# A change to a kernel

A Trainium2 kernel in raw Bass. Each change is traced through the code before it is run; then its result is given, and at the end why.

## The inputs

From the reference program:

~~~python
D_MODEL = 1024
BATCH = 1
SEQ = 1024
DEPTH = 1
DEC_BATCH = 8
DEC_SEQ = 8
PAST_LEN = 8192
PAGE_SIZE = 128
BRANCH_W = D_MODEL // 2
S5_W = BRANCH_W
S5_GROUP = 16
S5_GROUPS = S5_W // S5_GROUP
S5_STATE = 64
S5_DT_MIN = 1e-3
S5_DT_MAX = 1e-1
RWKV_W = BRANCH_W
RWKV_HEAD = 64
RWKV_HEADS = RWKV_W // RWKV_HEAD
DECAY_RANK = 64
ICLR_RANK = 64
GN_EPS = 64e-5
POOL_W = BRANCH_W
POOL_WINDOWS = (2, 4, 8, 16)
POOL_GROUPS = len(POOL_WINDOWS)
POOL_GW = POOL_W // POOL_GROUPS
POOL_BUF = max(POOL_WINDOWS) - 1
N_BRANCH = 3
RWKV_SHIFT_W = 3 * RWKV_W + DECAY_RANK + ICLR_RANK
IN_SIZES = (S5_W, S5_W, RWKV_SHIFT_W, RWKV_W, POOL_W, POOL_W, N_BRANCH * D_MODEL)
IN_W = sum(IN_SIZES)
IN_SPLITS = tuple(int(o) for o in np.cumsum(IN_SIZES)[:-1])
RWKV_SPLITS = tuple(int(o) for o in np.cumsum((RWKV_W, RWKV_W, RWKV_W, DECAY_RANK)))
NORM_EPS = 1e-6
kernel_name = "hybrid_s5_rwkv7_pool_gated_decoder_step"
~~~

The reference program's inputs, by name, type and shape:

~~~text
x_prompt: float32 [1, 1024, 1024]
x_sample: float32 [8, 8, 1024]
state_s5_re: float32 [1, 8, 32, 64]
state_s5_im: float32 [1, 8, 32, 64]
state_rwkv: float32 [1, 8, 8, 64, 64]
state_shift: float32 [1, 8, 1664]
state_pool: float32 [1, 8, 15, 512]
norm_pre: float32 [1, 1024]
norm_post: float32 [1, 1024]
w_in: float32 [1, 1024, 7296]
s5_lam_re: float32 [1, 32, 64]
s5_lam_im: float32 [1, 32, 64]
s5_log_dt: float32 [1, 32]
s5_b_re: float32 [1, 32, 64, 16]
s5_b_im: float32 [1, 32, 64, 16]
s5_c_re: float32 [1, 32, 16, 64]
s5_c_im: float32 [1, 32, 16, 64]
s5_d: float32 [1, 512]
s5_w_glu: float32 [1, 512, 512]
rwkv_mu: float32 [1, 1664]
rwkv_w0: float32 [1, 512]
rwkv_w_w2: float32 [1, 64, 512]
rwkv_a0: float32 [1, 512]
rwkv_w_a2: float32 [1, 64, 512]
rwkv_k_k: float32 [1, 512]
rwkv_k_a: float32 [1, 512]
rwkv_r_k: float32 [1, 8, 64]
rwkv_gn_w: float32 [1, 512]
rwkv_gn_b: float32 [1, 512]
pool_w: float32 [1, 4, 128, 128]
pool_scale: float32 [1, 512]
w_up_s5: float32 [1, 512, 1024]
w_up_rwkv: float32 [1, 512, 1024]
w_up_pool: float32 [1, 512, 1024]
w_o: float32 [1, 1024, 1024]
~~~

## The kernel

This version passes the check below. Parts that the changes do not touch are left out, as marked.

~~~python
from contextlib import ExitStack
import numpy as np
import concourse.bass as bass
from concourse import mybir
ALU = mybir.AluOpType
ACT = mybir.ActivationFunctionType
AX = mybir.AxisListType
F32 = mybir.dt.float32
F32R = mybir.dt.float32r
P = 128
D = 1024
KT = D // P
SEQ = 1024
NB, NS = 8, 8
NT = SEQ + NB * NS
W = 512
WB = W // P
H, HD = 8, 64
C = 64
RB = 13
G, GC = 32, 16
L5 = 8
J5 = NT // L5
JP = SEQ // L5
WIN = (2, 4, 8, 16)
BUF = 15
TILES = SEQ // P
NIN = 57
B_S5X, B_S5Z, B_RW, B_RWZ, B_PLX, B_PLZ, B_GATE = 0, 4, 8, 21, 25, 29, 33
CH = [(0, 384), (384, 384), (768, 320)]
# ... lines 31 to 46 left out
class Chain:
    def __init__(self, eng, sem, base=0):
        self.eng, self.sem, self.base, self.n = eng, sem, base, 0
    def after(self, ins):
        ins.then_inc(self.sem, 1)
        self.n += 1
    def wait(self, back=0):
# ... lines 54 to 66 stand in the diff
            pool.wait_ge(made, 1)
            pool.affine_select(out=e.ident, in_=e.ident, compare_op=ALU.not_equal, fill=1.0, base=0, pattern=[[-1, P]],
                               channel_multiplier=1).then_inc(made, 1)
# ... lines 70 to 75 left out
class Setup:
    def __init__(self, nc, io, e, ctx):
        sem = lambda n: ctx.enter_context(nc.semaphore(n))
        self.io, self.e = io, e
# ... lines 80 to 86 stand in the diff
        vsrc = {"mu": io["rwkv_mu"], "w0": io["rwkv_w0"], "a0": io["rwkv_a0"], "k_k": io["rwkv_k_k"],
                "k_a": io["rwkv_k_a"], "r_k": io["rwkv_r_k"].rearrange("l h n -> l (h n)"), "gn_w": io["rwkv_gn_w"],
                "gn_b": io["rwkv_gn_b"], "pool_scale": io["pool_scale"], "s5_d": io["s5_d"]}
        for name, (at, k) in VAT.items():
            sp.dma_start(rows[at:at + k, :], vsrc[name][0].rearrange("(b p) -> b p", p=P)).then_inc(loaded, 16)
# ... lines 92 to 98 stand in the diff
            ch.wait()
            ch.after(pool.affine_select(out=out, in_=out, compare_op=op, fill=fill, base=base,
                                        pattern=pattern, channel_multiplier=mult))
        for t, v in ((e.ones_bd, 1.0), (e.lv, 0.0), (e.up_strict, 1.0), (e.up_incl, 1.0),
                     (e.pair_st, 0.0), (e.s_strict, 1.0), (e.s_incl, 1.0), (e.eye2, 0.0),
                     (e.keep_p, 1.0), (e.keep_s, 1.0), (e.seq_of, 1.0)):
            ch.after(pool.memset(t, v))
        ch.wait()
        bd = e.ones_bd.rearrange("p (q r) -> p q r", r=HD)
        select(bd, 0, [[-HD, 2], [0, HD]], 1)
        select(bd, HD - 1, [[HD, 2], [0, HD]], -1)
        for h0 in (0, C):
            select(e.eye2[h0:h0 + C, :], 0, [[-1, C]], 1, 1.0, ALU.not_equal)
            for n in range(5):
                b = 2 << n
                v = e.lv[h0:h0 + C, n, :].rearrange("p (q h r) -> p q h r", h=2, r=b)[:, :, 1, :]
                ch.wait()
# ... lines 116 to 125 stand in the diff
                select(v, off, [[NS, NB], [1, NS]], -1)
                select(v, 0, [[-NS, NB], [0, NS]], 1)
                select(v, NS - 1, [[NS, NB], [0, NS]], -1)
            select(e.seq_of[h0:h0 + C, :], 0, [[-NS, NB]], 1)
            select(e.seq_of[h0:h0 + C, :], NS - 1, [[NS, NB]], -1)
        ch.wait()
        ch.after(pool.memset(e.keep_p.rearrange("p (q r) -> p q r", r=C)[:, :, 0:1], 0.0))
        ch.after(pool.memset(e.keep_s.rearrange("p (q r) -> p q r", r=NS)[:, :, 0:1], 0.0))
        ch.wait()
    def tensor(self, pe):
        e, rows, shift, ps, ps2, loaded, flipped = self.e, self.rows, self.shift, self.ps, self.ps2, self.loaded, self.flipped
        n_loads = len(VECS) + 3
        pe.wait_ge(loaded, 16 * n_loads)
        pe.transpose(ps[:, 0:NVEC], rows[:, :], e.ident[0:NVEC, 0:NVEC]).then_inc(flipped, 1)
        for b in range(RB):
            pe.transpose(ps2[:, b * NB:(b + 1) * NB], shift[:, b * P:(b + 1) * P],
                         e.ident[0:NB, 0:NB]).then_inc(flipped, 1)
    def vector(self, dve):
        e, ps, ps2, flipped, made = self.e, self.ps, self.ps2, self.flipped, self.made
        ch = Chain(dve, made)
        dve.wait_ge(flipped, 1 + RB)
# ... lines 147 to 149 left out
        at = VAT["k_a"][0]
        ch.after(dve.tensor_scalar(e.one_minus_ka[:, :], e.vec[:, at:at + 4], -1.0, 1.0, ALU.mult, ALU.add))
        ch.wait()
def phase_norm(nc, io, e):
    with ExitStack() as ctx:
        sem = lambda n: ctx.enter_context(nc.semaphore(n))
        sb = lambda n, s, d=F32: ctx.enter_context(nc.sbuf_tensor(n, s, d))
        xt, gpre_row, x_loaded, g_loaded = e.xt, e.gpre_row, e.x_loaded, e.g_loaded
        xn = sb("xn", [P, 2, D])
        junk = sb("junk", [P, D])
        ssum, root, rstd = sb("ssum", [P, 9]), sb("root", [P, 9]), sb("rstd", [P, 9])
        ps = [ctx.enter_context(nc.psum_tensor(f"hT{i}", [P, 512], F32)) for i in range(4)]
        sq_done, root_done, rs_done, xn_done, flipped, hi_done, lo_done = [sem(n) for n in (
            "sq_done", "root_done", "rs_done", "xn_done", "h_flipped", "hi_done", "lo_done")]
        tiles = [(t * P, P if t < TILES else NB * NS) for t in range(TILES + 1)]
        setup = Setup(nc, io, e, ctx)
# ... lines 166 to 180 stand in the diff
                    at, n = tiles[t]
                    act.wait_ge(flipped, t + 1)
# ... lines 183 to 208 stand in the diff
                    at, n = tiles[t]
                    for q in range(2):
                        dve.wait_ge(hi_done, 2 * t + q + 1)
                        v = ps[2 * (t % 2) + q][:, :].rearrange("p (k t) -> p k t", k=4)[:, :, 0:n]
                        dve.tensor_tensor(e.h_lo[:, 4 * q:4 * q + 4, at:at + n], v,
                                          e.h_hi[:, 4 * q:4 * q + 4, at:at + n].bitcast(F32), ALU.subtract).then_inc(lo_done, 1)
                dve.wait_ge(g_loaded, 16)
                for t, (at, n) in enumerate(tiles):
                    dve.wait_ge(root_done, t + 1)
                    dve.reciprocal(rstd[0:n, t:t + 1], root[0:n, t:t + 1]).then_inc(rs_done, 1)
# ... lines 219 to 232 stand in the diff
                        pe.wait_ge(lo_done, 2 * (t - 1))
                    for k in range(KT):
# ... lines 235 to 244 stand in the diff
def split_mm(pe, out, whi, wlo, xhi, xlo, first, last):
    pe.matmul(out, whi, xhi, start=first, stop=False)
    pe.matmul(out, whi, xlo, start=False, stop=False)
    return pe.matmul(out, wlo, xhi, start=False, stop=last)
class S5Params:
    PARTS = (("pw", 2 * (L5 + 1) * G), ("wv", 2 * 10 * G), ("bt", 2 * G * GC), ("cst", 2 * G * GC), ("h0", 2 * NB * G), ("mag8", G))
    SIZE = sum(n for _, n in PARTS)
    def __init__(self, tile):
        at = 0
        for name, n in self.PARTS:
            v = tile[:, at:at + n]
            at += n
            if name == "pw":
                self.pw = v.rearrange("p (z s g) -> p z s g", z=2, g=G)
            elif name == "wv":
                self.wv = v.rearrange("p (z s g) -> p z s g", z=2, g=G)
            elif name == "bt":
                self.bt = v.rearrange("p (z g c) -> p z g c", z=2, c=GC)
            elif name == "cst":
                self.cst = v.rearrange("p (z g c) -> p z g c", z=2, c=GC)
            elif name == "h0":
                self.h0 = v.rearrange("p (z b g) -> p z b g", z=2, g=G)
            else:
# ... lines 268 to 277 stand in the diff
        self.crow = room_a[:, 0:at].rearrange("p (k q n) -> p k q n", k=2, q=4)
        self.braw = room_a[:, at:2 * at].rearrange("p (k g c) -> p k g c", k=2, g=G)
        self.tmp = room_b[:, 0:at]
        self.h0rows = room_b[:, at:at + 4 * P].rearrange("p (k q n) -> p k q n", k=2, q=2)
        self.lam = room_b[0:G, at + 4 * P:at + 6 * P].rearrange("p (k n) -> p k n", k=2)
        self.lam_t = room_b[:, at + 6 * P:at + 6 * P + 2 * G].rearrange("p (q g) -> p q g", q=2)
        self.small = {n: room_c[:, k * G:(k + 1) * G] for k, n in enumerate((
            "dt", "ldt", "mag", "m2", "th", "k", "r", "sh", "si", "co", "ar", "ai", "den", "u1", "u2", "u3", "cor", "coi"))}
        self.kint = sb("par_kint", [P, G], mybir.dt.int32)[:, :]
        self.loaded, self.flipped, self.taken, self.angle, self.sines, self.chain, self.made = [sem("par_" + n) for n in (
            "loaded", "flipped", "taken", "angle", "sines", "chain", "made")]
    def sync(self, sp):
        io = self.io
        def ld(dst, src):
            sp.dma_start(dst, src).then_inc(self.loaded, 16)
        for half in range(2):
            hs = slice(HD * half, HD * half + HD)
            ld(self.lam[:, 0, hs], io["s5_lam_re"][0])
            ld(self.lam[:, 1, hs], io["s5_lam_im"][0])
            for k in range(2):
                re = half == k
                ld(self.braw[hs, k], io["s5_b_re" if re else "s5_b_im"][0].rearrange("g n c -> n g c"))
                ld(self.crow[:, k, :, hs], io["s5_c_re" if re else "s5_c_im"][0].rearrange("g c n -> (g c) n").rearrange("(q p) n -> p q n", p=P))
                ld(self.h0rows[:, k, :, hs], io["state_s5_re" if re else "state_s5_im"][0].rearrange("b g n -> (b g) n").rearrange("(q p) n -> p q n", p=P))
        ld(self.small["ldt"], io["s5_log_dt"].to_broadcast((P, G)))
# ... lines 303 to 317 left out
    def vector_take(self, dve):
        v = self.v
        dve.wait_ge(self.flipped, 1)
        dve.tensor_copy(self.lam_t.rearrange("p q g -> p (q g)"), self.ps[0][:, 0:2 * G]).then_inc(self.taken, 1)
        for z in range(2):
            dve.tensor_copy(v.cst[:, z].rearrange("p g c -> p (g c)"), self.c_ps[z][:, :]).then_inc(self.taken, 1)
        dve.tensor_copy(v.h0, self.ps[1][:, :].rearrange("p (k b g) -> p k b g", k=2, g=G)).then_inc(self.taken, 1)
    def vector(self, dve):
        ch = Chain(dve, self.chain)
        tt, ts = dve.tensor_tensor, dve.tensor_scalar
        dt, ldt, mag, m2, th, kf, r1, sh, si, co, ar, ai, den, u1, u2, u3, cor, coi = self.small.values()
        v, kint, tmp, L = self.v, self.kint, self.tmp, L5
# ... lines 330 to 406 left out
        for dst, (x, y, o) in ((cor, (lr, li, ALU.add)), (coi, (li, lr, ALU.subtract))):
# ... lines 408 to 411 left out
            op(tt(dst, u3, den, ALU.mult))
        op(ts(braw[0:HD, 1], braw[0:HD, 1], -1.0, None, ALU.mult))
        gb = lambda x: x.rearrange("p (g o) -> p g o", o=1).to_broadcast((P, G, GC))
        ta, tb = (tmp[:, k * 512:(k + 1) * 512].rearrange("p (g c) -> p g c", g=G) for k in range(2))
        for z, o in enumerate((ALU.add, ALU.subtract)):
# ... lines 417 to 422 left out
GB = G // WB
SUBS = [(0, 3), (3, 6), (6, 8)]
# ... lines 425 to 445 stand in the diff
        ebuf = ebuf_flat[:, :].rearrange("p (g s c) -> p g s c", g=GB, s=L)
        kt = ebuf_flat[0:GC, :].rearrange("p (g n) -> p g n", g=GB)
        rtmp = sb("rot_tmp", [P, 2, GB, JP // 2])
        u5, hprev, ycut = sb("s5_u", [P, GB, J5]), sb("s5_hprev", [P, GB, J5]), sb("s5_ycut", [P, GB, J5])
        xs, fin = sb("s5_x_sample", [P, G, NB]), sb("s5_fin", [P, G])
        ta_flat, t_b = sb("s5_ta", [P, 3 * 3 * JP]), sb("s5_tb", [P, 2, 3, JP])
        t_a = ta_flat[:, :].rearrange("p (n g j) -> p n g j", n=3, g=3)
        snew, fa, fb = (ta_flat[:, n * NB * G:(n + 1) * NB * G].rearrange("p (b g) -> p b g", g=G) for n in range(3))
        tq_all = sb("t5_tmp", [P, 3 * GB * GC])
        perm = sb("s5_perm", [P, P])
        skip, skip_diag = sb("s5_skip", [GC, G]), sb("s5_skip_diag", [GC, GB, GC])
        fin_rows, s_rows = sb("s5_fin_rows", [G, P]), sb("s5_s_rows", [P, 2, P])
        (etab, dtab_made, eflip, es_sb, es2_sb, kmm, k_sb, skip_loaded, skip_in, toep_zeroed, toep_loaded, u5_loaded, rot_made, permd,
         x_mm, x_used, scan, back, i_mm, hz, hdone, y_mm, y_sb, y_st, fins, finflip, fin_sb, out_st, chain, ptab) = [sem("s5_" + n) for n in (
# ... lines 460 to 462 left out
        gb = lambda x, m: x.rearrange("p (g o) -> p g o", o=1).to_broadcast((P, GB, m))
        def groups(b):
            return slice(GB * b, GB * b + GB)
        def sub(b, k):
            a, z = SUBS[k]
            return slice(a, z), z - a, 3 * b + k
        with nc.Block() as block:
# ... lines 470 to 476 stand in the diff
                        sp.dma_start(e.scratch[blocks[n]], out[:, n % R, :]).then_inc(stored[n % R], 16)
                def load_u5(b):
                    sp.wait_ge(stored[b % R], 16 * (b // R + 1))
                    if b:
                        sp.wait_ge(y_mm, 3 * b)
                    for s in range(L):
                        sp.dma_start(u5[GC * s:GC * s + GC, :, :], e.u5_scr.rearrange("(q c) b s j -> s c b q j", c=GC)[s][:, b]).then_inc(u5_loaded, 16)
                def load_toep(b):
                    sp.wait_ge(skip_in, 2 * (b + 1))
                    sp.wait_ge(toep_zeroed, 1)
                    for s in range(L):
                        sp.dma_start(toep[GC * s:GC * s + GC, :, GC * s:P], kt[:, :, 0:P - GC * s]).then_inc(toep_loaded, 16)
                def store_y(b):
# ... lines 490 to 496 stand in the diff
                        sp.wait_ge(lo_done, n - R + 1)
                        load_w(sp, io, e, n)
                    if n == len(blocks) + R - 1:
                        sp.wait_ge(fin_sb, 2)
                        for z, name in enumerate(("re", "im")):
# ... lines 502 to 504 left out
                    if n >= R:
                        store(n - R)
# ... lines 507 to 514 left out
                sp.wait_ge(y_st, 16 * WB * L)
                sp.wait_ge(out_st, 64)
            @block.gpsimd
            def _(pool):
                ch = Chain(pool, ptab)
                for r in range(R):
                    pool.memset(out[:, r, 0:1], 0.0).then_inc(zero, 1)
# ... lines 522 to 548 left out
                def rotate_back(b):
                    for k in range(len(SUBS)):
                        gr, n, at = sub(b, k)
                        pool.wait_ge(scan, GB * b + gr.stop)
# ... lines 553 to 555 left out
                for n in range(R, len(blocks) + 2):
                    if n < len(blocks) + AHEAD:
                        pool.wait_ge(hi_done, n + 1)
                        pool.tensor_tensor(wlo[n % R], wst[n % R], whi[n % R].bitcast(F32), ALU.subtract).then_inc(lo_done, 1)
# ... lines 560 to 568 left out
                pool.wait_ge(lo_done, len(blocks) + AHEAD)
            @block.vector
            def _(dve):
# ... lines 572 to 588 left out
                def tables(b):
                    gr = groups(b)
                    if b:
                        dve.wait_ge(toep_loaded, 16 * L * b)
# ... lines 593 to 600 left out
                    tt(skip_diag[:, :, :], e.ident[0:GC, 0:GC].rearrange("p (o c) -> p o c", o=1).to_broadcast((GC, GB, GC)),
                       skip[:, gr].rearrange("p (g o) -> p g o", o=1).to_broadcast((GC, GB, GC)), ALU.mult).then_inc(skip_in, 1)
                    dve.memset(hprev[:, :, 0:1], 0.0).then_inc(hz, 1)
                    dve.tensor_copy(hprev[:, :, JP:J5].rearrange("p g b -> p b g"), v.h0[:, 0, :, gr]).then_inc(hz, 1)
# ... lines 605 to 620 left out
                def forward(b, k):
# ... lines 622 to 634 left out
                    dve.wait_ge(scan, GB * b + gr.stop)
# ... lines 636 to 642 left out
                ab = [v.pw[:, z, L:L + 1, :].to_broadcast((P, NB, G)) for z in range(2)]
# ... lines 644 to 649 left out
                ch.wait()
                dve.sem_inc(fins, 2)
# ... lines 652 to 665 stand in the diff
                    if h:
                        pe.wait_ge(es_sb, 2 * b + 1)
# ... lines 668 to 673 left out
                def kernels(b, h):
# ... lines 675 to 679 left out
                    for g in range(4):
                        mm = pe.matmul(Q[4][0:GC, g * P:(g + 1) * P], v.bt[:, 0, GB * b + 4 * h + g, :],
                                       dtab[:, 4 * h + g, 0:L, :].rearrange("p t c -> p (t c)"), start=True, stop=True)
                    mm.then_inc(kmm, 1)
                def inputs(b, k):
                    gr, n, at = sub(b, k)
                    if k == 0:
                        pe.wait_ge(u5_loaded, 16 * L * (b + 1))
# ... lines 688 to 696 left out
                def turn(b, k):
# ... lines 698 to 700 left out
                    pe.wait_ge(scan, GB * b + gr.stop)
                    if at:
                        pe.wait_ge(hdone, at)
                    pe.matmul(Q[2][:, 0:n * JP], perm[:, :], gsc[:, gr, :].rearrange("p g j -> p (g j)"), start=True, stop=True).then_inc(i_mm, 1)
                def outputs(b, k):
                    gr, n, at = sub(b, k)
                    if k == 0:
                        pe.wait_ge(toep_loaded, 16 * L * (b + 1))
# ... lines 709 to 712 left out
                    for q, g in enumerate(range(gr.start, gr.stop)):
                        o = Q[3][:, q * J5:(q + 1) * J5]
                        pe.matmul(o, toep[:, g, :], u5[:, g, :], start=True, stop=False)
                        mm = pe.matmul(o, dtab[:, g, 1:L + 1, :].rearrange("p t c -> p (t c)"), hprev[:, g, :], start=False, stop=True)
# ... lines 717 to 728 left out
                def final_states():
                    pe.wait_ge(fins, 2)
                    pe.transpose(Q[0][0:G, 0:P], fin[:, :], e.ident).then_inc(finflip, 1)
# ... lines 732 to 742 stand in the diff
            @block.scalar
            def _(act):
                def split(n):
# ... lines 746 to 761 stand in the diff
                    if h == 0 and b:
                        act.wait_ge(x_mm, 3 * b)
                    act.activation(es[:, 0, r, :], Q[4][:, :].rearrange("p (g n) -> p g n", g=4), ACT.Copy).then_inc(es_sb, 1)
                    act.wait_ge(es_sb, 2 * b + h + 1)
                    act.activation(es[:, 1, r, 0:HD], es[:, 0, r, HD:P], ACT.Copy, scale=-1.0).then_inc(es2_sb, 1)
                    act.activation(es[:, 1, r, HD:P], es[:, 0, r, 0:HD], ACT.Copy).then_inc(es2_sb, 1)
                def take_kernels(b, h):
                    act.wait_ge(kmm, 2 * b + h + 1)
                    act.activation(kt[:, 4 * h:4 * h + 4, :], Q[4][0:GC, :].rearrange("p (g n) -> p g n", g=4), ACT.Copy).then_inc(k_sb, 1)
                def take_y(b, k):
                    gr, n, at = sub(b, k)
                    if k == 0 and b:
                        act.wait_ge(y_st, 16 * L * b)
                    act.wait_ge(y_mm, at + 1)
                    act.activation(ycut[:, gr, :], Q[3][:, 0:n * J5].rearrange("p (g j) -> p g j", g=n), ACT.Copy).then_inc(y_sb, 1)
                def s5(b, at):
                    if at in (3, 4):
                        take_es(b, at - 3)
                    if at in (5, 6):
                        take_kernels(b, at - 5)
# ... lines 782 to 799 stand in the diff
BEFORE = {"turn": 5, "A": 8, "T": 10, "X0": 12, "XT0": 14, "X1": 16, "XT1": 18, "X2": 20, "XT2": 22, "X3": 24, "XT3": 26,
          "X4": 28, "XT4": 28, "Z0": 30, "W0": 30, "S0": 32, "Z1": 33, "W1": 33, "S1": 35, "O": 36, "lora": 37, "ssq": 40,
# ... lines 802 to 805 left out
N_PIECES = N_FILL * 3 * PIECES
# ... lines 807 to 809 left out
def pieces(i, stage_name):
    at = HEAD["end"] + i * BEFORE["end"]
    if i < TILES:
# ... lines 813 to 820 left out
XB, TXB, XTB = (1, 2), (3, 5), (4, 0)
class Tile:
    def __init__(self, e, i, prompt):
        self.i, self.prompt = i, prompt
        self.T = P if prompt else NB * NS
        self.halves = (0, 1) if prompt else (0,)
        self.turned = slice(0, P) if prompt else slice(C, P)
        self.levels = 5 if prompt else 2
        self.strict = e.up_strict if prompt else e.s_strict
        self.incl = e.up_incl if prompt else e.s_incl
        self.keep = e.keep_p if prompt else e.keep_s
        self.step = C if prompt else NS
    def fv(self, t):
        return t[:, 0:4 * self.T].rearrange("p (b t) -> p b t", b=4)
def phase_rwkv(nc, io, e):
    with ExitStack() as ctx:
        sem = lambda n: nc.alloc_semaphore(name=n)
        sb = lambda n, s, d=F32: ctx.enter_context(nc.sbuf_tensor(n, s, d))
        wst, whi, wlo, stage = e.fw, e.fw_hi, e.fw_lo, sb("f_out", [P, 3, CH[0][1]])
        fps = [ctx.enter_context(nc.psum_tensor(f"f_ps{i}", [P, 512], F32)) for i in range(2)]
        fw_loaded = [sem(f"fw_loaded{i}") for i in range(2)]
        f_stored = [sem(f"f_stored{i}") for i in range(3)]
        fw_hi, fw_lo, f_mm, f_free = sem("fw_hi"), sem("fw_lo"), sem("f_mm"), sem("f_bank_free")
        tiles = ExitStack()
        sb = lambda n, s, d=F32: tiles.enter_context(nc.sbuf_tensor(n, s, d))
# ... lines 846 to 863 left out
        gsq, on = kf.rearrange("p (h k) -> p h k", h=H), xm
# ... lines 865 to 873 left out
        sb = lambda n, s, d=F32: ctx.enter_context(nc.sbuf_tensor(n, s, d))
# ... lines 875 to 888 left out
        with nc.sbuf_tensor("prompt_rows", [P, 2 * W], F32) as rows2:
# ... lines 890 to 896 left out
        (y5_loaded, w5_loaded, z5_loaded, gelu, u_made, out5, hi5, lo5, r_prod, r_hi, r_lo, gated, summed, m_hi, m_lo,
         t_loaded, flip_old, flip, tails, taken, stored, p_ready, p_chain, p_mm, p_out, p_hi, p_lo) = [sem("e_" + n) for n in (
             "y5_loaded", "w5_loaded", "z5_loaded", "gelu", "u_made", "out5", "hi5", "lo5", "r_prod", "r_hi", "r_lo", "gated", "summed",
             "m_hi", "m_lo", "t_loaded", "flip_old", "flip", "tails", "taken", "stored", "p_ready", "p_chain", "p_mm", "p_out", "p_hi", "p_lo")]
        yz_loaded = [sem(f"e_yz_loaded{i}") for i in range(2)]
        g_loaded = [sem(f"e_g_loaded{i}") for i in range(3)]
        ux_loaded = [sem(f"e_ux_loaded{i}") for i in range(2)]
# ... lines 904 to 906 left out
        Q = [ctx.enter_context(nc.psum_tensor(f"q{i}", [P, 512], F32)) for i in range(6)]
        ev = {n: sem("r_" + n) for n in (
# ... lines 909 to 914 left out
        def vb(name, T, blocks=None):
# ... lines 916 to 932 left out
        with nc.Block() as block:
            @block.sync
            def _(sp):
                def load_w(g):
                    if g >= 2:
                        sp.wait_ge(fw_lo, g - 1)
                    if g >= N_FILL:
                        br, m0 = divmod(2 * (g - N_FILL), KT)
                        for j in range(2):
                            sp.dma_start(wst[:, g % 2, WB * j:WB * j + WB], io[UP_WEIGHTS[br]][0].rearrange("(k p) (m n) -> m p k n", p=P, n=P)[m0 + j]).then_inc(fw_loaded[g % 2], 16)
                        return
                    b = FILL_BLOCKS[g]
                    sp.dma_start(wst[:, g % 2], io["w_in"][0, :, b * P:(b + 1) * P].rearrange("(k p) m -> p k m", p=P)).then_inc(fw_loaded[g % 2], 16)
                def load_raw(i):
                    if i:
                        sp.wait_ge(ev["pm"], i)
                    src = e.scratch[B_RW:B_RW + RB].rearrange("b p t -> p b t")
                    if i < TILES:
                        sp.dma_start(raw[:, :, :], src[:, :, i * P:i * P + P + 1]).then_inc(ev["raw_loaded"], 16)
# ... lines 952 to 1018 left out
            def _(pool):
                def lo(g):
                    pool.wait_ge(fw_hi, g + 1)
                    pool.tensor_tensor(wlo[:, g % 2], wst[:, g % 2], whi[:, g % 2].bitcast(F32), ALU.subtract).then_inc(fw_lo, 1)
# ... lines 1023 to 1068 left out
            def _(act):
                def hi(g):
                    act.wait_ge(fw_loaded[g % 2], w_count(g))
                    act.activation(whi[:, g % 2], wst[:, g % 2], ACT.Copy).then_inc(fw_hi, 1)
                act.sem_inc(fw_hi, AHEAD)
                act.sem_inc(f_free, 2)
                done = [0]
# ... lines 1076 to 1238 left out
                def take(q):
                    if q == 0:
                        act.activation(st_rows, Q[3][0:HD, :].rearrange("v (h k) -> v h k", k=HD), ACT.Copy).then_inc(taken, 1)
                    elif q < 5:
                        r = (q - 1) * 4
                        n = min(4, RB - r) * P
                        act.activation(shift_rows[:, r * P:r * P + n], Q[(4, 5, 3, 4)[q - 1]][0:1 + NB, 0:n], ACT.Copy).then_inc(taken, 1)
                    elif q == 5:
                        act.activation(rows_p, Q[5][0:BUF, :], ACT.Copy).then_inc(taken, 1)
                    else:
                        act.activation(rows_s[:, :], Q[3][0:NB * BUF, :], ACT.Copy).then_inc(taken, 1)
# ... lines 1250 to 1295 left out
            def _(dve):
# ... lines 1297 to 1363 left out
                def body(t):
# ... lines 1365 to 1387 left out
                    for n, (dst, m) in enumerate(((ak, t.strict), (rk, t.incl), (rb, t.incl)), 1):
                        to = rows
                        if n == 3 and not t.prompt:
                            dst, to = rk, slice(T, P)
# ... lines 1392 to 1521 left out
                def level(g, l):
                    d, lo = 1 << l, (2 << l) - 1
                    src, ssrc = (ux[:, g % 2], usx[:, g]) if l == 0 else (sums[:, (l - 1) % 2], ssums[:, (l - 1) % 2])
                    dst, sdst = sums[:, l % 2], ssums[:, l % 2]
# ... lines 1526 to 1532 left out
                def pool_block(g):
                    w, src, ssrc = WIN[g], sums[:, g % 2], ssums[:, g % 2]
# ... lines 1535 to 1639 left out
            def _(pe):
# ... lines 1641 to 1673 left out
                def fill_to(count):
                    while issued[0] < count:
                        u, part = divmod(issued[0], PIECES)
# ... lines 1677 to 1760 left out
                def body(t):
# ... lines 1762 to 1805 left out
                    for n in range(t.levels):
# ... lines 1807 to 1831 left out
                        for q in range(2):
# ... lines 1833 to 1835 left out
                            for h in range(4 * q, 4 * q + 4):
# ... lines 1837 to 1839 left out
                                for c in t.halves:
                                    xt = quad(XTB[q], 1 - c, 1 - c, (h % 4) * C, xm, tt_, h, **one)
# ... lines 1842 to 1992 left out
def phase_out(nc, io, e):
    with ExitStack() as ctx:
        sem = lambda n: ctx.enter_context(nc.semaphore(n))
        sb = lambda n, s, d=F32: ctx.enter_context(nc.sbuf_tensor(n, s, d))
        wst = sb("wo", [P, 2, D])
        whi, wlo = sb("wo_hi", [P, KT, D], F32R), sb("wo_lo", [P, KT, D], F32R)
        gpost = sb("gpost_row", [P, D])
        xt, yt = sb("x_res", [P, 2, D]), sb("y_out_tile", [P, 2, D])
        junk = sb("out_junk", [P, 512])
        ss, s1, root, rstd = sb("o_ss", [P, 2, 9]), sb("o_s1", [P, 9]), sb("o_root", [P, 9]), sb("o_rstd", [P, 9])
        ps = [ctx.enter_context(nc.psum_tensor(f"out_ps{i}", [P, 512], F32)) for i in range(8)]
        w_loaded = [sem(f"wo_loaded{i}") for i in range(2)]
        x_loaded = [sem(f"xr_loaded{i}") for i in range(2)]
        y_stored = [sem(f"yo_stored{i}") for i in range(2)]
        g_loaded, w_hi, w_lo, mm_done, sq, s1_done, root_done, rs, normed, summed = [sem("o_" + n) for n in (
            "g_loaded", "w_hi", "w_lo", "mm", "sq", "s1_done", "root_done", "rs", "normed", "summed")]
        tiles = [(t * P, P if t < TILES else NB * NS) for t in range(TILES + 1)]
        with nc.Block() as block:
            @block.sync
            def _(sp):
# ... lines 2013 to 2015 left out
                def load_x(t):
                    n = tiles[t][1]
                    sp.dma_start(xt[0:n, t % 2], rows("x_prompt" if t < TILES else "x_sample", t, n)).then_inc(x_loaded[t % 2], 16)
                for k in range(KT):
                    if k >= 2:
                        sp.wait_ge(w_lo, k - 1)
                    sp.dma_start(wst[:, k % 2], io["w_o"][0, k * P:(k + 1) * P, :]).then_inc(w_loaded[k % 2], 16)
                sp.dma_start(gpost[:, :], io["norm_post"].to_broadcast((P, D))).then_inc(g_loaded, 16)
                load_x(0)
                load_x(1)
                for t, (at, n) in enumerate(tiles):
                    sp.wait_ge(summed, t + 1)
                    sp.dma_start(rows("y_prompt" if t < TILES else "y_sample", t, n), yt[0:n, t % 2]).then_inc(y_stored[t % 2], 16)
# ... lines 2029 to 2033 left out
            def _(pool):
                for k in range(KT):
                    pool.wait_ge(w_hi, k + 1)
                    pool.tensor_tensor(wlo[:, k], wst[:, k % 2], whi[:, k].bitcast(F32), ALU.subtract).then_inc(w_lo, 1)
            @block.tensor
            def _(pe):
                def products(t, k):
# ... lines 2041 to 2045 left out
                    if k == KT - 1:
                        mm.then_inc(mm_done, 1)
                for k in range(KT):
                    pe.wait_ge(w_lo, k + 1)
# ... lines 2050 to 2056 left out
            def _(act):
                for k in range(KT):
                    act.wait_ge(w_loaded[k % 2], 16 * (k // 2 + 1))
                    act.activation(whi[:, k], wst[:, k % 2], ACT.Copy).then_inc(w_hi, 1)
                for t, (at, n) in enumerate(tiles):
                    act.wait_ge(mm_done, t + 1)
                    for h in range(2):
                        if t or h:
                            act.wait_ge(sq, 2 * t + h)
                        act.activation(junk[0:n, :], ps[2 * (t % 4) + h][0:n, :], ACT.Square, accum_out=ss[0:n, h, t:t + 1]).then_inc(sq, 1)
                    act.wait_ge(s1_done, t + 1)
                    act.activation(root[0:n, t:t + 1], s1[0:n, t:t + 1], ACT.Sqrt, scale=1.0 / D, bias=e.eps[0:n, 0:1]).then_inc(root_done, 1)
            @block.vector
            def _(dve):
                dve.wait_ge(g_loaded, 16)
                for t, (at, n) in enumerate(tiles):
# ... lines 2073 to 2075 left out
                    dve.reciprocal(rstd[0:n, t:t + 1], root[0:n, t:t + 1]).then_inc(rs, 1)
# ... lines 2077 to 2083 left out
                    dve.wait_ge(x_loaded[t % 2], 16 * (t // 2 + 1))
                    dve.wait_ge(normed, 2 * t + 2)
                    dve.tensor_tensor(yt[0:n, t % 2], yt[0:n, t % 2], xt[0:n, t % 2], ALU.add).then_inc(summed, 1)
def build(nc, io, outs):
# ... lines 2088 to 2094 left out
    with ExitStack() as ctx:
        sb = lambda n, s, d=F32: ctx.enter_context(nc.sbuf_tensor(n, s, d))
# ... lines 2097 to 2100 left out
        with ExitStack() as rctx:
# ... lines 2102 to 2114 left out
            e.shiftT = sb("shiftT", [P, RB, NB])[:, :, :]
            e.lora_w = sb("lora_w", [P, W])
            with nc.sbuf_tensor("early", [P, 2 * KT, NT], F32) as e.early:
                pass
            e.h_hi = sb("h_hi", [P, KT, NT], F32R)
            e.h_lo = sb("h_lo", [P, KT, NT], F32R)
            fctx = ExitStack()
            e.fw, e.fw_hi, e.fw_lo = (fctx.enter_context(nc.sbuf_tensor(n, [P, 2, KT, P], d)) for n, d in (
                ("fw", F32), ("fw_hi", F32R), ("fw_lo", F32R)))
            with ExitStack() as pctx:
                sbp = lambda n, s, d=F32: pctx.enter_context(nc.sbuf_tensor(n, s, d))
# ... lines 2126 to 2136 stand in the diff
                    phase_project(nc, io, e)
            with nc.sbuf_tensor("merged_hi", [P, KT, NT], F32R, side="right") as e.m_hi:
# ... lines 2139 to 2142 left out
            with nc.sbuf_tensor("merged_hi_kept", [P, KT, NT], F32R, side="right"):
# ... lines 2144 to 2195 left out
def kernel(**inputs):
# ... lines 2197 to 2201 left out
    arrays, io, outs = {}, {}, {}
    for name in _INS:
        a = _np.ascontiguousarray(inputs[name])
        arrays[f"in_{name}_dram"] = a
        io[name] = nc.dram_tensor(f"in_{name}_dram", a.shape, _mybir.dt.from_np(a.dtype), kind="ExternalInput").ap()
# ... lines 2207 to 2211 left out
~~~

## The check

Each version is built for the chip and then run in the instruction-level simulator with its race detector on. The run must end, and the outputs must be finite and agree with the reference within bounds. A version can fail by a data race, a semaphore race, a deadlock, NaN or inf, wrong values, a read of memory that it has not written, or a refusal by the build. The simulator fills memory that was never written with NaN and refuses most reads of bytes that still belong to an earlier tile.

## Change 1, to the kernel above

~~~diff
--- before.py
+++ after.py
@@ -54,13 +54,16 @@
         self.eng.wait_ge(self.sem, self.base + (self.n - back))
 class Env:
     pass
+XR = 5
 def phase_start(nc, io, e):
     with nc.semaphore("ident_made") as made, nc.semaphore("eps_made") as eps, nc.Block() as block:
         @block.sync
         def _(sp):
-            for t in range(3):
+            for t in range(XR):
                 sp.dma_start(e.xt[:, t, :], io["x_prompt"][0, t * P:(t + 1) * P, :]).then_inc(e.x_loaded[t], 16)
-            sp.dma_start(e.gpre_row[:, :], io["norm_pre"].to_broadcast((P, D))).then_inc(e.g_loaded, 16)
+                if t == 2:
+                    sp.dma_start(e.gpre_row[:, :], io["norm_pre"].to_broadcast((P, D))).then_inc(e.g_loaded, 16)
+            load_w(sp, io, e, 0)
         @block.gpsimd
         def _(pool):
             pool.memset(e.ident, 0.0).then_inc(made, 1)
@@ -80,7 +83,7 @@
         self.rows = ctx.enter_context(nc.sbuf_tensor("vec_rows", [NVEC, P], F32))
         self.shift = ctx.enter_context(nc.sbuf_tensor("shift_rows", [NB, RB * P], F32))
         self.ps = ctx.enter_context(nc.psum_tensor("setup_ps", [P, 512], F32))
-        self.ps2 = ctx.enter_context(nc.psum_tensor("setup_ps2", [P, 512], F32))
+        self.ps2 = self.ps[:, HD:HD + RB * NB]
         self.loaded, self.masks, self.flipped, self.made = sem("setup_loaded"), sem("setup_masks"), sem("setup_flipped"), sem("setup_made")
     def sync(self, sp):
         io, e, rows, shift, loaded = self.io, self.e, self.rows, self.shift, self.loaded
@@ -92,7 +95,7 @@
         sp.dma_start(shift[:, :], io["state_shift"][0]).then_inc(loaded, 16)
         sp.dma_start(e.lora_w[0:64, :], io["rwkv_w_w2"][0]).then_inc(loaded, 16)
         sp.dma_start(e.lora_w[64:128, :], io["rwkv_w_a2"][0]).then_inc(loaded, 16)
-    def gpsimd(self, pool):
+    def gpsimd(self, pool, lo):
         e, masks = self.e, self.masks
         ch = Chain(pool, masks)
         def select(out, base, pattern, mult, fill=0.0, op=ALU.is_ge):
@@ -116,10 +119,14 @@
                 ch.after(pool.memset(v, 1.0))
                 select(v, 0, [[-2 * b, C // (2 * b)], [0, b]], 1)
                 select(v, b - 1, [[2 * b, C // (2 * b)], [0, b]], -1)
+        ch.wait()
+        lo(0)
         for h0 in (0, C):
             select(e.up_strict[h0:h0 + C, :], -1, [[1, C]], -1)
             select(e.up_incl[h0:h0 + C, :], 0, [[1, C]], -1)
             select(e.pair_st[h0:h0 + C, :].rearrange("p (q h) -> p q h", h=2)[:, :, 1], 0, [[-2, C // 2]], 1, -1.0, ALU.not_equal)
+        ch.wait()
+        lo(1)
         for h0 in (0, C):
             for m, off in ((e.s_strict, -1), (e.s_incl, 0)):
                 v = m[h0:h0 + C, :].rearrange("p (q r) -> p q r", r=NS)
@@ -166,15 +173,15 @@
         with nc.Block() as block:
             @block.sync
             def _(sp):
-                for t, (at, n) in list(enumerate(tiles))[3:]:
-                    sp.wait_ge(xn_done, t - 2)
-                    sp.wait_ge(sq_done, t - 2)
+                for t, (at, n) in list(enumerate(tiles))[XR:]:
+                    sp.wait_ge(xn_done, t - XR + 1)
+                    sp.wait_ge(sq_done, t - XR + 1)
                     src = io["x_prompt"][0, at:at + n, :] if t < TILES else io["x_sample"].rearrange("b t d -> (b t) d")
-                    sp.dma_start(xt[0:n, t % 3, :], src).then_inc(x_loaded[t % 3], 16)
-                    if t == 4:
-                        for r in range(RW):
-                            load_w(sp, io, e, r)
+                    sp.dma_start(xt[0:n, t % XR, :], src).then_inc(x_loaded[t % XR], 16)
+                    if t < XR + 2:
+                        load_w(sp, io, e, t - XR + 1)
                 setup.sync(sp)
+                e.par.sync(sp)
             @block.scalar
             def _(act):
                 def hi(t):
@@ -183,26 +190,38 @@
                     for q in range(2):
                         v = ps[2 * (t % 2) + q][:, :].rearrange("p (k t) -> p k t", k=4)[:, :, 0:n]
                         act.activation(e.h_hi[:, 4 * q:4 * q + 4, at:at + n], v, ACT.Copy).then_inc(hi_done, 1)
+                def split(r):
+                    act.wait_ge(e.w_loaded[r], 16)
+                    act.activation(e.whi[r], e.wst[r], ACT.Copy).then_inc(e.w_hi, 1)
+                def take(u):
+                    act.wait_ge(e.p_mm, u + 1)
+                    act.activation(chunked(e.proj_out[:, u, 1:1 + NT], 0, CH[0][1]), by_time(e.proj_ps[u][:, 0:CH[0][1]]), ACT.Copy).then_inc(e.p_ev, 1)
                 for t, (at, n) in enumerate(tiles):
-                    act.wait_ge(x_loaded[t % 3], 16 * (t // 3 + 1))
+                    act.wait_ge(x_loaded[t % XR], 16 * (t // XR + 1))
                     if t:
                         act.wait_ge(sq_done, t)
-                    act.activation(junk[0:n, :], xt[0:n, t % 3, :], ACT.Square, accum_out=ssum[0:n, t:t + 1]).then_inc(sq_done, 1)
+                    act.activation(junk[0:n, :], xt[0:n, t % XR, :], ACT.Square, accum_out=ssum[0:n, t:t + 1]).then_inc(sq_done, 1)
                     act.wait_ge(sq_done, t + 1)
                     act.activation(root[0:n, t:t + 1], ssum[0:n, t:t + 1], ACT.Sqrt, scale=1.0 / D, bias=e.eps[0:n, 0:1]).then_inc(root_done, 1)
-                    if t:
-                        hi(t - 1)
-                    if t >= 6:
-                        r = t - 6
-                        act.wait_ge(e.w_loaded[r], 16)
-                        act.activation(e.whi[r], e.wst[r], ACT.Copy).then_inc(e.w_hi, 1)
-                hi(len(tiles) - 1)
+                    if t == 3:
+                        split(0)
+                    if t >= 2:
+                        hi(t - 2)
+                    if t in (5, 6):
+                        split(t - 4)
+                take(0)
+                hi(TILES - 1)
+                hi(TILES)
+                take(1)
+                take(2)
             @block.gpsimd
             def _(pool):
-                setup.gpsimd(pool)
-                for r in range(RW):
+                def lo(r):
                     pool.wait_ge(e.w_hi, r + 1)
                     pool.tensor_tensor(e.wlo[r], e.wst[r], e.whi[r].bitcast(F32), ALU.subtract).then_inc(e.w_lo, 1)
+                    pool.wait_ge(e.w_lo, r + 1)
+                setup.gpsimd(pool, lo)
+                lo(2)
             @block.vector
             def _(dve):
                 def lo(t):
@@ -219,14 +238,26 @@
                     dve.wait_ge(rs_done, t + 1)
                     if t >= 2:
                         dve.wait_ge(flipped, t - 1)
-                    dve.scalar_tensor_tensor(out=xn[0:n, t % 2, :], in0=xt[0:n, t % 3, :], scalar=rstd[0:n, t:t + 1],
+                    dve.scalar_tensor_tensor(out=xn[0:n, t % 2, :], in0=xt[0:n, t % XR, :], scalar=rstd[0:n, t:t + 1],
                                              in1=gpre_row[0:n, :], op0=ALU.mult, op1=ALU.mult).then_inc(xn_done, 1)
-                    if t:
-                        lo(t - 1)
-                lo(len(tiles) - 1)
+                    if t >= 2:
+                        lo(t - 2)
+                lo(TILES - 1)
+                lo(TILES)
                 setup.vector(dve)
             @block.tensor
             def _(pe):
+                def first_unit(piece):
+                    u, part = divmod(piece, PIECES)
+                    if part == 0:
+                        pe.wait_ge(lo_done, 2 * 3)
+                        pe.wait_ge(e.w_lo, u + 1)
+                    w = CH[0][1]
+                    for k in range(2 * part, 2 * part + 2):
+                        mm = split_mm(pe, e.proj_ps[u][:, 0:w], e.whi[u][:, k], e.wlo[u][:, k], e.h_hi[:, k, 0:w], e.h_lo[:, k, 0:w], k == 0, k == KT - 1)
+                    if part == PIECES - 1:
+                        mm.then_inc(e.p_mm, 1)
+                done = 0
                 for t, (at, n) in enumerate(tiles):
                     pe.wait_ge(xn_done, t + 1)
                     if t >= 2:
@@ -235,10 +266,20 @@
                         mm = pe.transpose(ps[2 * (t % 2) + k // 4][:, (k % 4) * P:(k % 4) * P + n],
                                           xn[0:n, t % 2, k * P:(k + 1) * P], e.ident[0:n, 0:n])
                     mm.then_inc(flipped, 1)
+                    for piece in range(done, UNITS_AFTER[t]):
+                        first_unit(piece)
+                    done = UNITS_AFTER[t]
                 setup.tensor(pe)
 FIRST_BLOCKS = [B_S5X + b for b in range(4)] + [B_RW + b for b in range(RB)] + [B_PLX + b for b in range(4)]
 RW = 3
 AHEAD = 2
+UNITS_AFTER = (0, 0, 0, 0, 1, 3, 5, 7, 12)
+UNITS = [(n, 0) for n in range(RW)] + [(n, c) for n in range(RW) for c in (1, 2)] + [(n, c) for n in range(RW, len(FIRST_BLOCKS)) for c in range(3)]
+LAST_UNIT = [max(u for u, (m, c) in enumerate(UNITS) if m == n) for n in range(len(FIRST_BLOCKS))]
+def chunked(row, at, w):
+    return row.rearrange("p (s j) -> p s j", s=L5)[:, :, at // L5:(at + w) // L5]
+def by_time(ps):
+    return ps.rearrange("p (j s) -> p s j", s=L5)
 def load_w(sp, io, e, n):
     b = (FIRST_BLOCKS + FILL_BLOCKS[:AHEAD])[n]
     sp.dma_start(e.wst[n % RW], io["w_in"][0, :, b * P:(b + 1) * P].rearrange("(k p) m -> p k m", p=P)).then_inc(e.w_loaded[n % RW], 16)
@@ -268,10 +309,10 @@
                 self.mag8 = v
 class MakeParams:
     LOADS = 17
-    def __init__(self, nc, io, ctx, ps, c_ps, room_a, room_b, room_c):
+    def __init__(self, nc, io, ctx, room_a, room_b, room_c):
         sem = lambda n: ctx.enter_context(nc.semaphore(n))
         sb = lambda n, s, d=F32: ctx.enter_context(nc.sbuf_tensor(n, s, d))
-        self.io, self.ps, self.c_ps = io, ps, c_ps
+        self.io = io
         self.tile = sb("par_tile", [P, S5Params.SIZE])
         self.v = S5Params(self.tile)
         at = 2 * G * GC
@@ -425,21 +466,21 @@
 def phase_project(nc, io, e):
     blocks, R = FIRST_BLOCKS, RW
     n_it, L = len(blocks) // R, L5
-    units = 3 * len(blocks)
+    units = len(UNITS)
     with ExitStack() as ctx:
         sem = lambda n: nc.alloc_semaphore(name=n)
         sb = lambda n, s, d=F32: ctx.enter_context(nc.sbuf_tensor(n, s, d))
         wst, whi, wlo, w_loaded, hi_done, lo_done = e.wst, e.whi, e.wlo, e.w_loaded, e.w_hi, e.w_lo
-        out = sb("proj_out", [P, R, NT + 1])
-        ps = [ctx.enter_context(nc.psum_tensor(f"proj_ps{i}", [P, 512], F32)) for i in range(R)]
+        out, ps = e.proj_out, e.proj_ps
         Q = [ctx.enter_context(nc.psum_tensor(f"s5_ps{i}", [P, 512], F32)) for i in range(5)]
         stored = [sem(f"p_stored{i}") for i in range(R)]
-        mm_done, ev_done, zero = [sem(n) for n in ("p_mm", "p_ev", "p_zero")]
-        es_flat, rot_flat, gsc_flat = sb("s5_es", [P, 2 * GB * P]), sb("s5_rot", [P, 2 * GB * JP]), sb("s5_scan", [P, GB * JP])
+        mm_done, ev_done, zero = e.p_mm, e.p_ev, sem("p_zero")
+        es_flat, rot_flat, gsc_flat = e.s5_rooms
         es = es_flat[:, :].rearrange("p (z g n) -> p z g n", z=2, g=GB)
         rot = rot_flat[:, :].rearrange("p (z g j) -> p z g j", z=2, g=GB)
         gsc = gsc_flat[:, :].rearrange("p (g j) -> p g j", g=GB)
-        par = MakeParams(nc, io, ctx, Q[0:2], Q[2:4], es_flat, rot_flat, gsc_flat)
+        par = e.par
+        par.ps, par.c_ps = Q[0:2], Q[2:4]
         v = par.v
         dtab, toep = sb("s5_dtab", [P, GB, L + 1, GC]), sb("s5_toep", [P, GB, P])
         ebuf_flat = sb("s5_ebuf", [P, GB * L * GC])
@@ -470,7 +511,7 @@
             @block.sync
             def _(sp):
                 def store(n):
-                    sp.wait_ge(ev_done, 3 * (n + 1))
+                    sp.wait_ge(ev_done, LAST_UNIT[n] + 1)
                     if n < WB:
                         sp.dma_start(e.u5_scr[:, n], out[:, n % R, 1:1 + NT].rearrange("p (s j) -> p s j", s=L)).then_inc(stored[n % R], 16)
                     else:
@@ -490,7 +531,6 @@
                     sp.wait_ge(y_sb, 3 * (b + 1))
                     for t in range(L):
                         sp.dma_start(e.y5_scr.rearrange("(q c) b t j -> t c b q j", c=GC)[t][:, b], ycut[GC * t:GC * t + GC, :, :]).then_inc(y_st, 16)
-                par.sync(sp)
                 sp.dma_start(skip[:, :], io["s5_d"][0].rearrange("(g c) -> c g", c=GC), allow_slow_non_contiguous=True).then_inc(skip_loaded, 16)
                 for n in range(len(blocks) + R):
                     if R <= n < len(blocks) + AHEAD:
@@ -652,14 +692,13 @@
             @block.tensor
             def _(pe):
                 def project(u):
-                    n, c = divmod(u, 3)
+                    n, c = UNITS[u]
                     at, w = CH[c]
                     if c == 0:
                         pe.wait_ge(lo_done, n + 1)
-                    if u >= R:
-                        pe.wait_ge(ev_done, u - 2)
+                    pe.wait_ge(ev_done, u - 2)
                     for k in range(KT):
-                        mm = split_mm(pe, ps[c][:, 0:w], whi[n % R][:, k], wlo[n % R][:, k], e.h_hi[:, k, at:at + w],
+                        mm = split_mm(pe, ps[u % R][:, 0:w], whi[n % R][:, k], wlo[n % R][:, k], e.h_hi[:, k, at:at + w],
                                       e.h_lo[:, k, at:at + w], k == 0, k == KT - 1)
                     mm.then_inc(mm_done, 1)
                 def flip(b, h):
@@ -732,11 +771,11 @@
                     for q in range(2):
                         mm = pe.transpose(Q[1][:, q * P:(q + 1) * P], snew[:, 4 * q:4 * q + 4, :].rearrange("p b g -> p (b g)"), e.ident)
                     mm.then_inc(finflip, 1)
-                for u in range(units):
+                for u in range(R, units):
                     if u == units - 1:
                         final_states()
                     project(u)
-                    if u == 1:
+                    if u == R:
                         par.tensor(pe, e)
                     if u >= FIRST_S5:
                         s5(*divmod(u - FIRST_S5, PER_BATCH))
@@ -746,16 +785,15 @@
                     act.wait_ge(w_loaded[n % R], 16 * (n // R + 1))
                     act.activation(whi[n % R], wst[n % R], ACT.Copy).then_inc(hi_done, 1)
                 def take(u):
-                    n, c = divmod(u, 3)
+                    n, c = UNITS[u]
                     at, w = CH[c]
-                    if c == 0 and n >= R:
+                    if c == 0:
                         act.wait_ge(stored[n % R], 16 * (n // R))
                     act.wait_ge(mm_done, u + 1)
                     if n < WB:
-                        dst = out[:, n % R, 1:1 + NT].rearrange("p (s j) -> p s j", s=L)[:, :, at // L:(at + w) // L]
-                        act.activation(dst, ps[c][:, 0:w].rearrange("p (j s) -> p s j", s=L), ACT.Copy).then_inc(ev_done, 1)
+                        act.activation(chunked(out[:, n % R, 1:1 + NT], at, w), by_time(ps[u % R][:, 0:w]), ACT.Copy).then_inc(ev_done, 1)
                     else:
-                        act.activation(out[:, n % R, 1 + at:1 + at + w], ps[c][:, 0:w], ACT.Copy).then_inc(ev_done, 1)
+                        act.activation(out[:, n % R, 1 + at:1 + at + w], ps[u % R][:, 0:w], ACT.Copy).then_inc(ev_done, 1)
                 def take_es(b, h):
                     r = slice(4 * h, 4 * h + 4)
                     act.wait_ge(eflip, 2 * b + h + 1)
@@ -782,18 +820,18 @@
                     if at in (9, 10, 11):
                         take_y(b, at - 9)
                 act.wait_ge(zero, R)
-                for u in range(units):
+                for u in range(R, units):
                     if u == units - 1:
                         act.wait_ge(finflip, 2)
                         act.activation(fin_rows[:, :], Q[0][0:G, 0:P], ACT.Copy).then_inc(fin_sb, 1)
                         act.activation(s_rows[:, :, :], Q[1][:, 0:2 * P].rearrange("p (q n) -> p q n", q=2), ACT.Copy).then_inc(fin_sb, 1)
                     take(u)
-                    if u == 9:
+                    if u == 6:
                         par.scalar(act)
                     if u >= FIRST_S5:
                         s5(*divmod(u - FIRST_S5, PER_BATCH))
-                    if u % 3 == 2 and u // 3 + R < len(blocks) + AHEAD:
-                        split(u // 3 + R)
+                    if u in LAST_UNIT and LAST_UNIT.index(u) + R < len(blocks) + AHEAD:
+                        split(LAST_UNIT.index(u) + R)
 FILL_BLOCKS = ([B_S5Z + b for b in range(4)] + [B_RWZ + b for b in range(4)] + [B_PLZ + b for b in range(4)]
                + [B_GATE + b for b in range(24)])
 PIECES = 4
@@ -2126,11 +2164,16 @@
                 semp = lambda n: pctx.enter_context(nc.semaphore(n))
                 e.wst, e.whi, e.wlo = ([x[:, 0], x[:, 1], sbp(n, [P, KT, P], d)[:, :, :]] for x, n, d in (
                     (e.fw, "w3", F32), (e.fw_hi, "w3_hi", F32R), (e.fw_lo, "w3_lo", F32R)))
+                e.proj_out = sbp("proj_out", [P, RW, NT + 1])
+                e.s5_rooms = [sbp(n, [P, k]) for n, k in (("s5_es", 2 * GB * P), ("s5_rot", 2 * GB * JP), ("s5_scan", GB * JP))]
+                e.par = MakeParams(nc, io, pctx, *e.s5_rooms)
+                e.proj_ps = [pctx.enter_context(nc.psum_tensor(f"proj_ps{i}", [P, 512], F32)) for i in range(RW)]
+                e.p_mm, e.p_ev = semp("p_mm"), semp("p_ev")
                 e.w_loaded, e.w_hi, e.w_lo = [semp(f"pw_loaded{i}") for i in range(RW)], semp("pw_hi"), semp("pw_lo")
                 with ExitStack() as nctx:
                     e.xt, e.gpre_row = (nctx.enter_context(nc.sbuf_tensor(n, s, F32, side="right")) for n, s in (
-                        ("xt", [P, 3, D]), ("gpre_row", [P, D])))
-                    e.x_loaded, e.g_loaded = [semp(f"x_loaded{i}") for i in range(3)], semp("g_loaded")
+                        ("xt", [P, XR, D]), ("gpre_row", [P, D])))
+                    e.x_loaded, e.g_loaded = [semp(f"x_loaded{i}") for i in range(XR)], semp("g_loaded")
                     phase_start(nc, io, e)
                     phase_norm(nc, io, e)
                 with nc.cleanup_on_exit():
~~~

### Trace

1. Hunks in order.
- `phase_start`: `xt` ring becomes XR = 5, `gpre_row` loads after t = 2, and `load_w(…, 0)` fills `e.wst[0]`.
- `Setup`: `ps2` becomes columns 64 to 167 of `setup_ps`. `gpsimd` takes a callback `lo`, called for 0 and 1 between mask groups.
- Norm sync: ring waits on XR, `load_w` 1 and 2 at t = 5 and 6, `e.par.sync` last.
- Norm scalar: `split`, `take`, `hi` delayed by one tile.
- Norm gpsimd and vector: `lo` moved and delayed.
- Norm tensor: `first_unit` pieces into `e.proj_ps[u]`.
- Module level: `UNITS_AFTER`, `UNITS`, `LAST_UNIT`, `chunked`, `by_time`.
- `MakeParams`: no PSUM arguments, built in `build`.
- `phase_project`: units run from R with bank `u % R`; stores and splits follow `LAST_UNIT`; `par.tensor` at u = 3 and `par.scalar` at u = 6.
- `build`: `proj_out`, three rooms, `par`, three PSUM banks and two semaphores move to `pctx`.

2. Is the x ring safe? The load of t = 5 into slot 0 waits `xn_done` and `sq_done` ≥ 1, so both readers of tile 0 have finished. t = 8 into slot 3 waits for 4, covering tile 3. The reader waits `x_loaded[t % XR]` ≥ `16 * (t // XR + 1)`: 16 for t = 4, 32 for t = 5. Each semaphore has at most one load in flight, because the second load waits for the consumer of the first. This closes.

3. Are the early weights loaded and split in order? Block 0 comes from `phase_start`; `if t < XR + 2` with t = 5 gives block 1 and with t = 6 block 2. ACT's `split(0)` runs at t = 3, and `split(t - 4)` at 5 and 6 gives 1 and 2. Each waits its own `w_loaded[r]` ≥ 16. Pool's `lo(r)` waits `w_hi` ≥ r + 1 and then its own `w_lo`. The `ch.wait()` before each call and inside the next `select` keeps the mask chain intact. Only ACT raises `w_hi` and only Pool raises `w_lo`, so each count names one operation.

4. Does the delayed hi/lo pipeline stall? PE at tile t needs `xn_done` ≥ t + 1 and, from t = 2, `lo_done` ≥ 2(t − 1).
- t = 2: DVE makes xn(2) after `flipped` ≥ 1, then `lo(0)`, which waits for ACT's `hi(0)`. ACT issues that after the square and root of tile 2, without needing tile 2's transpose.
- t = 5: `hi(3)` needs `flipped` ≥ 4, from PE's tile 3. `lo(3)` gives `lo_done` 8, which is what PE's tile 5 waits for.
- t = 8: `hi(6)` and `lo(6)` give 14, matching the wait. Tiles 7 and 8 then follow on both engines.
xn(t) overwrites `xn[t % 2]` only after `flipped` ≥ t − 1. PSUM pair t % 2 is rewritten only after `lo(t - 2)`, itself after `hi(t - 2)`. No cycle appears.

5. Do the pieces read finished data? With PIECES = 4, `UNITS_AFTER` gives piece 0 after t = 4, pieces 1 and 2 after t = 5, 3 and 4 after t = 6, 5 and 6 after t = 7, and 7 to 11 after t = 8: twelve pieces, three units. Each unit reads columns 0 to 383, tiles 0 to 2, and part 0 waits `lo_done` ≥ 6, exactly those three tiles. `lo_done` follows `hi_done`, so `h_hi` is covered too. `w_lo` ≥ u + 1 covers both weight halves. The ks are 2·part and 2·part + 1, so start is set at k = 0 and stop at k = 7.
Does an intervening transpose disturb an open group? The Trainium skill's PSUM page limits a start's clearing to its own bank and quadrants. The transposes use the four `hT` banks and the units use `proj_ps`, so the partial sums survive.

6. Could the units deadlock against ACT? `take(0)` waits `p_mm` ≥ 1, raised at piece 3 after tile 6. Piece 4 waits `w_lo` ≥ 2, needing `split(1)` from ACT's t = 5 and Pool's second mask group; neither waits for PE past tile 3. ACT blocked in `take(0)` holds back `hi(7)`, but PE needs only `lo(6)` for tile 8, and `hi(6)` precedes `take(0)`. Unit 2 waits `w_lo` ≥ 3, from `split(2)` and Pool's last `lo(2)`. `take(1)` and `take(2)` come after `hi(8)`. There is no loop.

7. Shape of the early take: `chunked` on 1088 elements gives [P, 8, 136] sliced 0:48, and `by_time` on 384 gives [P, 8, 48]. Blocks 0 to 2 are all below WB, so this layout matches the later `take`. ACT reads one `proj_ps` bank while PE writes another.

8. Is the shared setup bank full or colliding? NVEC is defined in unseen lines; by the names in `vsrc`, mu takes 13 rows and nine others take 4 each, 49 in all, below HD = 64. The `ps2` columns end at 168. All fourteen fp32 transposes precede DVE's wait `1 + RB`, so no read overlaps a write. A start clears bits, not data, so earlier columns stay. The DVE copy lines are left out; slicing an access pattern works as slicing the tensor did if they index it.

9. PSUM count: norm holds 3 + 4 + 1 = 8 banks; project holds 3 + 5 = 8. Both fit exactly.

10. SBUF in norm, bytes per partition. h_hi and h_lo 69632; fw trio 24576; w3 trio 12288; proj_out 13068; rooms 8192 + 8192 + 4096; par_tile 3808·4 = 15232; kint 128; xt 20480; gpre 4096; xn 8192; junk 4096; statistics 108; setup rows 512 + 6656. The sum is 199544. The limit is about 208 KiB, leaving about 13,300 for constants. It likely fits with a few KiB over, but it cannot be proved here.

11. Are the parameter loads safe a phase earlier? The rooms are in `pctx`, apart from `xn` and the right-side `xt`. LOADS is 17: 8 per half plus one. Nothing in norm touches the rooms. Consumers' waits in `par.tensor` lie in unseen, unchanged lines, and `par.ps` and `par.c_ps` are set before use.

12. Project order. `UNITS` gives 3:(0,1), 4:(0,2), 5:(1,1), 6:(1,2), 7:(2,1), 8:(2,2), 9:(3,0), then 3n + c. `LAST_UNIT` is 4, 6, 8, 11, up to 62.
- u = 3 uses bank 0 and waits `ev_done` ≥ 1, meaning `take(0)` done. u = 30 waits 28, covering take(27) on the same bank. u = 62 waits 60, covering take(59).
- `store(0)` waits 5, meaning takes 0 to 4. `take(9)` waits `stored[0]` ≥ 16 before overwriting slot 0.
- `split(3)` after take(4) overwrites `whi[0]` once units 0, 3 and 4 are finished; Pool's `wlo[0]` follows it. Unit 9 waits `lo_done` ≥ 4.
- Sync loads block 4 after `store(0)` is issued, needing ev 5, while `split(4)` follows take(6). Block 5 needs ev 7, and `split(5)` follows take(8).
No wait looks forward. Unit 3 has no weight wait, but `w_lo` reached 3 in norm and the block boundary separates them.

13. Do `par.tensor` at u = 3 and `par.scalar` at u = 6 hold? PE flips after project(3), needing only take(0). ACT at u = 6 may wait for DVE, whose inputs come from that flip, earlier in PE's queue. The bodies are left out, but their relative order is kept.

14. Weighing: every new wait has its producer earlier, and banks and slots balance. The riskiest new access is PE reading `e.h_hi` and `e.h_lo` inside norm, closed by `pe.wait_ge(lo_done, 2 * 3)`. The residual doubt is the SBUF total with its unseen constants. The forecast is a pass.

Verdict before the run: it passes the check (chance of passing: 84 in 100).

### Result

The version passed the check. It also gave the right result on a Trainium2 chip.

## Why change 1 passed

A near version failed with a data race:

~~~text
RaceCondition: Serialization hazard (Pool instruction with Q7 core 0 reading SBUF partitions 64-79 then Pool instruction with Q7 core 4 reading SBUF partitions 64-79): the earlier instruction is Pool instruction #52 and engine Pool is only synchronized with Pool instructions through #51 when the current instruction issues; two Q7 cores both reading, or both writing, the same 16 SBUF partitions at the same time can corrupt data and hang the Pool engine (seen on trn2 hardware). Make the Pool engine wait for the earlier instruction's completion before it issues the current one.
Earlier instruction:
[cut]
~~~

From that version to this one:

~~~diff
--- before.py
+++ after.py
@@ -120,4 +120,5 @@
                 select(v, 0, [[-2 * b, C // (2 * b)], [0, b]], 1)
                 select(v, b - 1, [[2 * b, C // (2 * b)], [0, b]], -1)
+        ch.wait()
         lo(0)
         for h0 in (0, C):
@@ -125,4 +126,5 @@
             select(e.up_incl[h0:h0 + C, :], 0, [[1, C]], -1)
             select(e.pair_st[h0:h0 + C, :].rearrange("p (q h) -> p q h", h=2)[:, :, 1], 0, [[-2, C // 2]], 1, -1.0, ALU.not_equal)
+        ch.wait()
         lo(1)
         for h0 in (0, C):
@@ -218,4 +220,5 @@
                     pool.wait_ge(e.w_hi, r + 1)
                     pool.tensor_tensor(e.wlo[r], e.wst[r], e.whi[r].bitcast(F32), ALU.subtract).then_inc(e.w_lo, 1)
+                    pool.wait_ge(e.w_lo, r + 1)
                 setup.gpsimd(pool, lo)
                 lo(2)
~~~

The easiest place to break was the weight subtraction inserted into the Pool mask chain. `select` waits before its own `affine_select`, not after. The last select of each group before `lo` works on `h0 = C`, partitions 64 to 127, so core 0 takes 64-79. `lo(r)` then runs a `tensor_tensor` over 128 partitions, where core 4 takes 64-79. The added `ch.wait()` before `lo(0)` and before `lo(1)` completes that select first.

The near version lacked these waits. Its message shows core 0 reading 64-79, then core 4 reading 64-79, synchronized only through #51. The pair is likely the last select before `lo(0)` and the subtraction, since the instructions are not printed.

The third hunk, `pool.wait_ge(e.w_lo, r + 1)`, makes Pool wait for the subtraction itself before the next selects; here the first of those has `h0 = 0`, partition 0 like the subtraction, so it does not form the message's pair with it. That hunk is not run separately.

The rule that two cores must not both read, or both write, the same 16 partitions at once comes from the message. The Trainium skill's GPSIMD page adds that consecutive Pool instructions are no barrier between cores. The version also gave the right result on a chip.

The trace in hindsight. Step 3 decided it only partly. It saw the waits and credited them with keeping "the mask chain intact", but never compared the start partitions, 64 against 0, so the cross-core hazard was missed. Step 14 named a different access as riskiest.

Step 11 is loosely worded where it says "Nothing in norm touches the rooms". The loads it asks about, in `e.par.sync(sp)`, run in `phase_norm` and write `lam`, `braw`, `crow`, `h0rows` and `ldt` there; its conclusion needs only that nothing else in norm does, and the printed lines show nothing else.

The other counts recompute, including 199544 bytes, 8 banks, 17 loads and units 3 to 62. Step 8 (`NVEC`, inferred as 49), step 10 (unseen constants) and step 13 (left-out bodies) rested on unseen lines. The pass settles that the space fits and that these orders hold in the run.

To carry over. When a Pool instruction is inserted among others whose operands start at a different partition, check that Pool waits for completion both before it and after it.
